# A change to a kernel

A Trainium2 kernel in Tile. Each change is traced through the code before it is run; then its result is given, and at the end why.

## The inputs

From the reference program:

~~~python
D_MODEL = 1024
BATCH = 1
SEQ = 256
DEPTH = 2
D_FF = 2816
FFN_RES_SCALE = 0.5
RMS_EPS = 1e-6
PLE_DIM = 256
QBLK = 128
A_HEADS = 8
A_KV_HEADS = 2
A_GROUP = A_HEADS // A_KV_HEADS
A_HEAD_DIM = 64
WINDOW = 128
B_HEADS = 8
B_Q_LORA = 256
B_KV_LORA = 128
B_NOPE_DIM = 64
B_ROPE_DIM = 32
B_V_DIM = 64
ROPE_THETA = 10000.0
C_HEADS = 16
C_HEAD_DIM = 64
FORGET_BIAS_CENTER = 3.0
N_EVEN = (DEPTH + 1) // 2
N_ODD = DEPTH // 2
EVEN_IN_SPLITS = (A_HEADS * A_HEAD_DIM, A_KV_HEADS * A_HEAD_DIM, A_KV_HEADS * A_HEAD_DIM, B_Q_LORA, B_KV_LORA, B_ROPE_DIM)
EVEN_IN_DIM = A_HEADS * A_HEAD_DIM + 2 * A_KV_HEADS * A_HEAD_DIM + B_Q_LORA + B_KV_LORA + B_ROPE_DIM
EVEN_MIX_DIM = A_HEADS * A_HEAD_DIM + B_HEADS * B_V_DIM
ODD_MIX_DIM = C_HEADS * C_HEAD_DIM
ODD_IN_DIM = 3 * ODD_MIX_DIM + C_HEADS
DEPTH_2 = 1
N_MEM = 256
EPS = 1e-6
NEG = -1e30
MOBA_HEADS = 8
MOBA_HD = 64
MOBA_WIDTH = MOBA_HEADS * MOBA_HD
MOBA_BLOCK = 256
MOBA_TOPK = 3
Q_CHUNK = 128
GMLP_GROUPS = 8
def setup_inputs(seed=0):
    out = dict(first_inputs(seed))
    for name, value in second_inputs(seed + 1).items():
        if name != "x":
            out[name + "_2"] = value
    return out
def setup_inputs(seed=0):
    import zlib
    import numpy as np
    out = dict(_drawn_inputs(seed))
    spreads = {}
    factors = {'ple_norm': 2.811,
     'ev_sinks': 3.7,
     'ev_cq_norm': 4.412,
     'ev_ckv_norm': 3.123,
     'norm_mix_g_2': 4.866,
     'gmlp_norm_g_2': 8.0,
     'norm_xa_g_2': 8.0,
     'norm_mem_g_2': 8.0,
     'norm_ffn_g_2': 30.88,
     'final_g_2': 31.968}
    for name, (base, spread) in spreads.items():
        noise = np.random.default_rng([zlib.crc32(name.encode()), seed]).standard_normal(out[name].shape)
        drawn = base * np.exp(spread * noise) if base else spread * noise
        out[name] = __import__('jax').numpy.asarray(drawn.astype(out[name].dtype))
    for name, factor in factors.items():
        out[name] = (out[name] * factor).astype(out[name].dtype)
    return out
~~~

## The kernel

This version passes the check below. Parts that the changes do not touch are left out, as marked.

~~~python
import numpy as np
import concourse.bass as bass
import concourse.tile as tile
from concourse import mybir
F = mybir.dt.float32
R = mybir.dt.float32r
I32 = mybir.dt.int32
U32 = mybir.dt.uint32
I16 = mybir.dt.int16
B16 = mybir.dt.bfloat16
H16 = mybir.dt.float16
AF = mybir.ActivationFunctionType
OP = mybir.AluOpType
AX = mybir.AxisListType
D = 1024
# ... lines 16 to 18 left out
EPS = 1e-6
# ... lines 20 to 50 left out
def close(units):
    out, wait = [], 0.0
    for u in units:
        if u.fn is None:
# ... lines 55 to 64 left out
class Body:
# ... lines 66 to 68 left out
    def sb(self, shape, dt, tag, bufs=1):
        return self.pool.tile(shape, dt, name=tag, tag=tag, bufs=bufs)
    def slot(self, tag, bufs, n, dt=F):
        return self.sb([128, n], dt, tag, bufs)
    def short(self, dt=F):
        return self.slot("s", 10, 512, dt)
    def ps(self, shape, tag):
        bufs = 2 if tag[0] == "a" else 1
        full = self.psum.tile([128, 512], F, name=tag, tag=tag, bufs=bufs)
        n = int(np.prod(shape[1:]))
        v = full[:shape[0], :n]
        if len(shape) == 3:
            v = v.rearrange("p (a b) -> p a b", a=shape[1])
        elif len(shape) == 4:
            v = v.rearrange("p (a b c) -> p a b c", a=shape[1], b=shape[2])
        return v
    def defer(self, fn, wait=0.0):
        self.pending.append((self.end + wait, fn))
    def mm3(self, out, xh, xl, wh, wl, start, stop):
        t = self.nc.tensor
        t.matmul(out, xh, wh, start=start, stop=False)
        t.matmul(out, xh, wl, start=False, stop=False)
        t.matmul(out, xl, wh, start=False, stop=stop)
    def lin(self, t, key, nk, cols, getx, tag, done, group=None):
        w = sum(c[1] for c in cols)
        per = group or max(1, PIECE // w)
        st = {}
        for k0 in range(0, nk, per):
            ks = list(range(k0, min(nk, k0 + per)))
            def fn(wv, ks=ks):
                if ks[0] == 0:
                    st["ps"] = self.ps([128, w], tag)
                for (wh, wl), k in zip(wv, ks):
                    xh, xl = getx(k)
                    self.mm3(st["ps"], xh, xl, wh, wl, k == 0, k == nk - 1)
                if ks[-1] == nk - 1:
                    self.defer(lambda: done(st["ps"]))
            yield Unit(fn, 3 * w * len(ks) / 2380.0, [(key, k, tuple(cols)) for k in ks])
    def lin2(self, t, key, nk, getx, tags, done, last_split=True):
        st = {}
        n = nk - 2 if last_split else nk
        for k in range(n):
            def fn(wv, k=k):
                if k == 0:
                    st[0], st[1] = self.ps([128, 512], tags[0]), self.ps([128, 512], tags[1])
                xh, xl = getx(k)
                for hf in range(2):
                    self.mm3(st[hf], xh, xl, wv[hf][0], wv[hf][1], k == 0, k == nk - 1)
                if k == nk - 1:
                    self.defer(lambda: (done(0, st[0]), done(1, st[1])))
            yield Unit(fn, 1.28, [(key, k, ((0, 512),)), (key, k, ((512, 512),))])
        if not last_split:
            return
        for hf in range(2):
            def fn(wv, hf=hf):
                if nk == 2:
                    st[hf] = self.ps([128, 512], tags[hf])
                for i, k in enumerate((nk - 2, nk - 1)):
                    xh, xl = getx(k)
# ... lines 128 to 158 stand in the diff
        for j in range(n):
            nc.tensor.transpose(tp[:, j, :], src[:, 128 * j:128 * j + 128], self.ident)
        if gain is None:
            if scale is None:
                nc.scalar.activation(dh, tp, AF.Copy)
                nc.vector.tensor_tensor(dl, tp, dh.bitcast(F), op=OP.subtract)
            else:
                nc.scalar.activation(dh, tp, AF.Copy, scale=scale)
                nc.vector.scalar_tensor_tensor(dl, tp, scale, dh.bitcast(F), op0=OP.mult, op1=OP.subtract)
        else:
            for j in range(n):
                nc.scalar.activation(dh[:, j, :], tp[:, j, :], AF.Copy, scale=gain[:, j:j + 1])
            for j in range(n):
                nc.vector.scalar_tensor_tensor(dl[:, j, :], tp[:, j, :], gain[:, j:j + 1],
                                               dh[:, j, :].bitcast(F), op0=OP.mult, op1=OP.subtract)
    def prime(self, fn):
        x = self.sb([128, 1], F, "prime")
# ... lines 176 to 189 stand in the diff
            def run(_):
                gains = self.gfin if name == "fin" else self.gcols
                s = self.h[t] if src is None else src(t)
                self.split_T(s[:, 512 * hf:512 * hf + 512], 4, self.xH[t][:, 4 * hf:4 * hf + 4, :],
                             self.xL[t][:, 4 * hf:4 * hf + 4, :], f"{tags[hf]}{t}",
# ... lines 195 to 203 stand in the diff
                self.prime(fn)
        if name in EARLY:
            yield Unit(part(0), 0.43, back=[(2, SOON[0]), (1, SOON[1])])
            yield Unit(part(1), 0.43, back=[(2, SOON[2])])
        else:
            yield gap(pre)
            yield Unit(part(0), 0.43)
            yield Unit(part(1), 0.43)
        yield Unit(stats, 0.0)
        yield gap(post)
    def ffn(self, t, key, normname):
        nc = self.nc
        yield from self.norm(t, normname, fn=None if key == "ffa0" else AF.Silu)
        act = {}
        aT = {}
        acc = {}
        def gu(c):
            def done(ps):
                w = self.short()
                sg = w[:, :256]
                nc.scalar.activation(sg, ps[:, :256], AF.Silu, scale=self.rs[t])
                act[c] = w[:, 256:512]
                nc.vector.scalar_tensor_tensor(act[c], ps[:, 256:], self.rs[t], sg, op0=OP.mult, op1=OP.mult)
            return list(self.lin(t, key + "gu", 8, [(256 * c, 256), (FF + 256 * c, 256)], self.getx(t), f"m{t}", done))
        def tr(c):
            w = cut(self.short(R), 128)
            aT[c] = w[:, :2], w[:, 2:]
            self.split_T(act.pop(c), 2, *aT[c], f"p{t}")
        def dn(c):
            last = c == NCH - 1
            for i in range(2):
                def fn(wv, i=i):
                    if c == 0 and i == 0:
                        acc[0], acc[1] = self.ps([128, 512], f"a{t}"), self.ps([128, 512], f"a{t}")
                    h, l = aT[c]
                    for j in range(2):
                        k, hf = (j, i) if last else (i, j)
                        self.mm3(acc[hf], h[:, k, :], l[:, k, :], wv[j][0], wv[j][1],
                                 c == 0 and k == 0, last and k == 1)
                    if last:
                        hs = self.h[t][:, 512 * i:512 * i + 512]
                        nc.vector.scalar_tensor_tensor(hs, acc[i], 0.5, hs, op0=OP.mult, op1=OP.add)
                if last:
                    b = [(key + "dn", 2 * c + j, ((512 * i, 512),)) for j in range(2)]
                else:
                    b = [(key + "dn", 2 * c + i, ((512 * j, 512),)) for j in range(2)]
                yield Unit(fn, 1.28, b)
        for c in range(NCH):
            us = gu(c)
            if c > 0:
# ... lines 254 to 272 left out
    def ple(self, t, i):
# ... lines 274 to 284 left out
        ns = list(self.norm(t, f"ple_norm{i}", tags="mp", half=True))
        yield ns[0]
        yield from self.lin2(t, f"plep{i}", 2, lambda k: (pp["H"][:, k, :], pp["L"][:, k, :]),
                             (f"a{t}", f"a{t}"), pdone)
        yield from ns[1:]
        def gdone(hf):
            def done(ps):
                th = self.sb([128, 512], F, "rope", 2)
                nc.scalar.activation(th, ps, AF.Tanh, scale=self.hr[t])
                nc.vector.scalar_tensor_tensor(th, th, 1.0, pp[hf], op0=OP.add, op1=OP.mult)
                hs = self.h[t][:, 512 * hf:512 * hf + 512]
                nc.vector.scalar_tensor_tensor(hs, th, 0.5, hs, op0=OP.mult, op1=OP.add)
            return done
        for hf in range(2):
            yield from self.lin(t, f"pleg{i}", 8, [(512 * hf, 512)], self.getx(t), f"{'mp'[hf]}{t}", gdone(hf))
    def attn(self, t, nh, nk, qk, v, hd, out, scale, mask, sink=None, cq=None, tags=("p", "m")):
# ... lines 301 to 306 left out
        def scores(g):
            def fn(_):
                s = [cut(self.short(), K) for _ in range(nk)]
                sm = self.sb([128, 6, 4], F, "sm", 4)
                mx, neg, den = sm[:, 0], sm[:, 1], sm[:, 2]
                for b in range(0, 4, hb):
# ... lines 313 to 317 left out
                    for j in range(b, b + hb):
                        m, o, i = mask(4 * g + j), s[j // hb][:, j % hb, :], ps[:, j - b, :]
                        if m is None:
                            m = self.mask[:, :128].unsqueeze(1).to_broadcast([128, nk, 128])
                            o, i = cut(o, 128), cut(i, 128)
                        nc.vector.tensor_tensor_reduce(
                            out=o, in0=i, in1=m, op0=OP.add, op1=OP.max, scale=scale, scalar=-3e38,
                            accum_out=mx[:, j:j + 1])
                    k = slice(b, b + hb)
                    if sink is not None:
                        nc.vector.tensor_tensor(mx[:, k], mx[:, k], sink(g)[:, k], op=OP.max)
                    if cq is not None:
                        nc.vector.tensor_tensor(sm[:, 3, k], mx[:, k], cq(g)[:, k], op=OP.add)
# ... lines 331 to 333 left out
                if sink is not None:
# ... lines 335 to 337 left out
        def exps(g, b):
            def fn(_):
                s, sm = st[g]
                neg, den = sm[:, 1], sm[:, 2]
                for j in range(b, b + hb):
                    e = s[j // hb][:, j % hb, :]
                    nc.scalar.activation(e, e, AF.Exp, bias=neg[:, j:j + 1], accum_out=den[:, j:j + 1])
                if sink is not None and b + hb == 4:
                    nc.scalar.activation(sm[:, 4], sm[:, 3], AF.Exp)
                    nc.gpsimd.tensor_tensor(den, den, sm[:, 4], op=OP.add)
# ... lines 348 to 356 left out
        def trans(g):
            def fn(_):
                s, _ = st[g]
                pT = []
                for i, b in enumerate(range(0, 4, hb)):
# ... lines 362 to 365 left out
                    p = self.sb([128, 512], F, "pTs", 4).rearrange("p (a b c) -> p a b c", a=hb, b=nk)
# ... lines 367 to 402 left out
            yield [W[g]]
            yield [T[g]]
            yield [P[g]]
    def outT(self, t, c0=0):
        return lambda c, n: (self.xH[t][:, c0 + c:c0 + c + n, :], self.xL[t][:, c0 + c:c0 + c + n, :])
    def rope(self, src, dst, t, cs, nh, half, eng):
        nc = self.nc
        s4 = src.rearrange("p n (u f) -> p n u f", u=2)
        d4 = dst.rearrange("p n (u f) -> p n u f", u=2)
        tmp = self.sb([128, 512], F, "rope", 2)
        t4 = tmp[:, :nh * 2 * half].rearrange("p (n u f) -> p n u f", n=nh, u=2)
        cb = cs[:, 0].unsqueeze(1).to_broadcast([128, nh, half])
        sb = cs[:, 1].unsqueeze(1).to_broadcast([128, nh, half])
        for u in range(2):
            eng.tensor_tensor(t4[:, :, u, :], s4[:, :, 1 - u, :], sb, op=OP.mult)
            nc.vector.tensor_tensor(d4[:, :, u, :], s4[:, :, u, :], cb, op=OP.mult)
        nc.vector.tensor_tensor(d4[:, :, 0, :], d4[:, :, 0, :], t4[:, :, 0, :], op=OP.subtract)
        nc.vector.tensor_tensor(d4[:, :, 1, :], d4[:, :, 1, :], t4[:, :, 1, :], op=OP.add)
    def heads_T(self, src, w, n, dst, tag):
        nc = self.nc
        tp = self.ps([128, n, 128], tag)
        for j in range(n):
            nc.tensor.transpose(tp[:w, j, :], src[:, j, :], self.ident)
        nc.scalar.activation(dst, tp[:w], AF.Copy)
    def residual(self, t):
        def done(hf, ps):
            hs = self.h[t][:, 512 * hf:512 * hf + 512]
            self.nc.vector.tensor_tensor(hs, ps, hs, op=OP.add)
        return done
    def even(self, t):
        nc = self.nc
        yield from self.norm(t, "mix_norm0")
        V = self.ev.setdefault(t, {})
        def e1(ps):
            V["kt"] = self.slot("KT", 2, 2048)
            V["vs"] = self.slot("V", 2, 1024)
            V["ex"] = self.slot("E", 2, 1024)
            V["c1"] = self.slot("C1", 2, 1040)
            V["c2"] = self.slot("C2", 2, 1040)
            V["kcatT"] = cut(V["kt"][:, :1024], 128)
            V["v"] = V["kt"][:, 1024:1536]
            V["akT"] = cut(V["kt"][:, 1536:1664], 128)
            V["av"] = V["kt"][:, 1664:1792]
            V["aqT"] = cut(V["vs"][:, :512], 128)
            V["e0"] = V["vs"][:, 512:928]
            V["aq"], V["qr"], V["ak"] = V["ex"][:, :512], V["ex"][:, 512:768], V["ex"][:, 768:896]
            V["qcat"], V["kcat"] = cut(V["c1"][:, :768], 96), cut(V["c2"][:, :768], 96)
            nc.scalar.activation(V["ak"], ps[:, :128], AF.Copy, scale=self.rs[t])
            nc.scalar.activation(V["av"], ps[:, 128:], AF.Copy, scale=self.rs[t])
# ... lines 452 to 461 stand in the diff
            nc.vector.tensor_copy(V["kcat"][:, :, 64:], kr.to_broadcast([128, 8, 32]))
        def e2(ps):
            nc.scalar.activation(V["aq"], ps, AF.Copy, scale=self.rs[t])
        def lora_T(_):
            V["lH"], V["lL"] = (cut(self.short(R)[:, :384], 128) for _ in range(2))
            self.split_T(V["e0"], 3, V["lH"], V["lL"], f"p{t}", gain=self.gcols[:, 96:99])
        def akT(_):
            self.heads_T(V["ak"].unsqueeze(1), 128, 1, V["akT"], f"a{t}")
        def uq0(ps):
            nc.scalar.activation(V["qcat"][:, :, :64], ps.rearrange("p (h d) -> p h d", h=8), AF.Copy, scale=V["rq"])
        def uq1(ps):
            qr = V["qr"]
            nc.scalar.activation(qr, ps, AF.Copy, scale=V["rq"])
            self.rope(qr.rearrange("p (h d) -> p h d", h=8), V["qcat"][:, :, 64:], t, self.csB[t], 8, 16, nc.vector)
        def aqT(_):
            self.heads_T(V["aq"].rearrange("p (n w) -> p n w", n=4), 128, 4, V["aqT"], f"p{t}")
        def kv(hf, ps):
            if hf == 0:
                nc.scalar.activation(V["kcat"][:, :, :64], ps.rearrange("p (h d) -> p h d", h=8), AF.Copy,
                                     scale=V["rkv"])
            else:
                nc.scalar.activation(V["v"], ps, AF.Copy, scale=V["rkv"])
        def aqk(h):
            g, j = divmod(h, 4)
            q = V["aqT"][64 * g:64 * g + 64, j, :]
            return q, [self.ev[c]["akT"][64 * g:64 * g + 64, 0, :] for c in range(t + 1)]
        a = list(self.attn(
            t, 8, t + 1, aqk, lambda h: [self.ev[c]["av"][:, 64 * (h // 4):64 * (h // 4) + 64] for c in range(t + 1)],
            64, self.outT(t), 0.125,
            mask=lambda h: self.alibi[:, h, 128 * (1 - t):], sink=lambda g: self.sinks[:, 4 * g:4 * g + 4],
            tags=("p", "a")))
        def catT(nm, hf):
            def fn(_):
                if nm == "qcat":
                    V["qcatT", hf] = cut(self.short(), 128)
                    d = V["qcatT", hf]
                else:
                    d = V["kcatT"][:, 4 * hf:4 * hf + 4, :]
                self.heads_T(V[nm][:, 4 * hf:4 * hf + 4, :], 96, 4, d[:96], f"{'pm'[nm == 'kcat']}{t}")
            return Unit(fn, 0.5)
        b = list(self.attn(
            t, 8, t + 1, lambda h: (V["qcatT", h // 4][:96, h % 4, :],
                                    [self.ev[c]["kcatT"][:96, h, :] for c in range(t + 1)]),
            lambda h: [self.ev[c]["v"][:, 64 * h:64 * h + 64] for c in range(t + 1)],
            64, self.outT(t, 4), 96.0 ** -0.5, mask=lambda h: self.mask[:, 128 * (1 - t):]))
        x = self.getx(t)
        def lx(k):
            return V["lH"][:, k], V["lL"][:, k]
        u1, u2, u0 = (list(self.lin(t, "ev_in", 8, [c], x, f"{tag}{t}", done)) for c, tag, done in
                      (((416, 256), "p", e1), ((672, 512), "m", e2), ((0, 416), "m", e0)))
# ... lines 512 to 519 left out
        cT = {(nm, hf): catT(nm, hf) for nm in ("qcat", "kcat") for hf in range(2)}
        cT["qcat", 0].deps.append((uq[1], 2.2))
        cT["kcat", 0].deps.append((ukv[0], 1.0))
        for hf in range(2):
# ... lines 524 to 531 left out
    def sb_later(self, V, key, shape, tag, bufs):
        def get():
            if key not in V:
                V[key] = self.sb(shape, F, tag, bufs)
            return V[key]
        return get
    def odd(self, t):
        nc = self.nc
        yield from self.norm(t, "mix_norm1")
        V = self.od.setdefault(t, {})
        def fdone(ps):
            w = self.sb([128, 5, 16], F, "fw")
            nc.vector.scalar_tensor_tensor(w[:, 0], ps, self.rs[t], self.bf, op0=OP.mult, op1=OP.add)
            nc.vector.scalar_tensor_tensor(w[:, 1], w[:, 0], -1.0, w[:, 0], op0=OP.mult, op1=OP.max)
            nc.scalar.activation(w[:, 2], w[:, 1], AF.Exp, scale=-1.0)
            nc.scalar.activation(w[:, 3], w[:, 2], AF.Ln, bias=1.0)
            V["lf"] = self.sb([128, 16], F, "lf", 2)
# ... lines 549 to 551 left out
        def cat(nm, hf, w):
            def done(ps):
                if hf == 0:
                    V[nm] = cut(self.slot("C1" if nm == "q" else "C2", 2, 1040), 65)
                    if nm == "q":
                        nc.gpsimd.memset(V[nm][:, :, 64:], -8.0)
                nc.scalar.activation(V[nm][:, 8 * hf:8 * hf + 8, :64], ps.rearrange("p (h d) -> p h d", h=8), AF.Copy,
                                     scale=self.rs[t])
            return done
        def vdone(hf):
            def done(ps):
                if hf == 0:
                    V["v"] = self.slot("V", 2, 1024)
                nc.scalar.activation(V["v"][:, 512 * hf:512 * hf + 512], ps, AF.Copy, scale=self.rs[t])
            return done
        def cum(_):
# ... lines 568 to 573 left out
            V["c"] = self.sb([128, 16], F, "fc", 2)
            nc.vector.tensor_copy(V["c"], ps)
            nc.vector.tensor_copy(V["k"][:, :, 64:], V["c"].unsqueeze(2))
        def catT(nm, g):
            def fn(_):
                if nm == "q":
                    V["qT", g] = cut(self.slot("qT", 4, 512), 128)
                    d = V["qT", g]
                else:
                    if g == 0:
                        V["kT"] = cut(self.slot("KT", 2, 2048), 128)
                    d = V["kT"][:, 4 * g:4 * g + 4, :]
                self.heads_T(V[nm][:, 4 * g:4 * g + 4, :], 65, 4, d[:65], f"p{t}")
            return Unit(fn, 0.5)
        def outs(c, n):
            if c >= 4:
                return self.xH[t][:, c:c + n, :], self.xL[t][:, c:c + n, :]
            if c == 0:
                w = cut(self.slot("ao", 2, 1024, R), 128)
                V["oH"], V["oL"] = w[:, :4], w[:, 4:]
            return V["oH"][:, c:c + n, :], V["oL"][:, c:c + n, :]
        def ox(k):
            return (V["oH"][:, k], V["oL"][:, k]) if k < 4 else (self.xH[t][:, k, :], self.xL[t][:, k, :])
        x = self.getx(t)
        k0, k1, q0, q1, v0, v1 = (list(self.lin(t, "od_in", 8, [(c, 512)], x, f"m{t}", done)) for c, done in
                                  ((1024, cat("k", 0, 65)), (1536, cat("k", 1, 65)), (0, cat("q", 0, 65)),
                                   (512, cat("q", 1, 65)), (2048, vdone(0)), (2560, vdone(1))))
        b = list(self.attn(
            t, 16, t + 1, lambda h: (V["qT", h // 4][:65, h % 4, :],
                                     [self.od[c]["kT"][:65, h, :] for c in range(t + 1)]),
            lambda h: [self.od[c]["v"][:, 64 * h:64 * h + 64] for c in range(t + 1)],
            64, outs, 0.125, mask=lambda h: self.mask[:, 128 * (1 - t):],
            cq=lambda g: V["c"][:, 4 * g:4 * g + 4], tags=("p", "a")))
        S0, S1, W0, T0, P0, S2, W1, T1, P1, S3, W2, T2, P2, W3, T3, P3 = b
        kT, qT = ([catT(nm, g) for g in range(4)] for nm in "kq")
        for g, S in enumerate((S0, S1, S2, S3)):
            S[0].deps += [(kT[g], 1.0), (qT[g], 1.0)]
        yield from k0
        yield Unit(cum, 0.1)
        yield from [*q0[:2], kT[0], *q0[2:], kT[1], *k1[:2], qT[0], k1[2], *S0, k1[3], qT[1], q1[0], *S1, *q1[1:3], kT[2], q1[3],
                    kT[3], v0[0], qT[2], *W0, v0[1], *S2, *v0[2:], *W1, v1[0], *T0, v1[1], *P0, v1[2], *T1, v1[3], *P1, qT[3],
                    *S3, *W2, *T2, *P2, *W3, *T3, *P3]
        yield gap(0.6)
        yield from self.lin2(t, "od_out", 8, ox, (f"a{t}", f"a{t}"), self.residual(t))
    def memkv(self, t):
        nc = self.nc
        V = self.xa.setdefault(t, {})
        gi = GAINS.index("norm_mem_g_2") * 8
        def load(_):
            V["mem"] = self.slot("C2", 2, 1040)[:, :1024]
            w = self.slot("C1", 2, 1040)
            V["kT"], V["v"] = cut(w[:, :512], 128), w[:, 512:1024]
# ... lines 626 to 634 stand in the diff
                             gain=self.gcols[:, gi + 4 * hf:gi + 4 * hf + 4])
            return fn
        def kdone(ps):
            V["kn"] = cut(self.sb([128, 512], F, "rope", 2), 128)
            nc.scalar.activation(V["kn"].rearrange("p a b -> p (a b)"), ps, AF.Copy, scale=V["rm"])
        def vdone(ps):
            nc.scalar.activation(V["v"], ps, AF.Copy, scale=V["rm"])
        def kT(_):
            self.heads_T(V["kn"], 128, 4, V["kT"], f"p{t}")
        def x(k):
            return tuple(m[:, k % 4, :] for m in V["m"][k // 4])
        return ([Unit(load, 0.0)], [Unit(stats, 0.0)], [Unit(half(0), 0.5), Unit(half(1), 0.5)],
                list(self.lin(t, "xa_kv", 8, [(0, 512)], x, f"m{t}", kdone)), Unit(kT, 0.5),
                list(self.lin(t, "xa_kv", 8, [(512, 512)], x, f"m{t}", vdone)))
    def fin1(self, t):
        nc = self.nc
        fin_g = {}
        def load(_):
            fin_g[0] = self.slot("E", 2, 1024)
# ... lines 654 to 666 stand in the diff
            nc.vector.tensor_scalar(self.h[t], self.h[t], fin_g["r"], None, op0=OP.mult)
        ns = list(self.norm(t, "fin"))
        return [Unit(load, 0.0)] + ns[:3] + [Unit(stats, 0.0)] + ns[4:], [Unit(scale, 0.0), self.mark(t, "fin1")]
    def mix2(self, t):
        nc = self.nc
        V = self.m2.setdefault(t, {})
        ns, late = self.fin1(t)
        yield from ns
        x = self.getx(t)
        def qk(nm):
            def done(ps):
                if nm == "k":
                    V["c1"], V["c2"] = self.slot("C1", 2, 1040), self.slot("C2", 2, 1040)
                    V["kt"], V["vs"] = self.slot("KT", 2, 2048), self.slot("V", 2, 1024)
                    V["ex"] = self.slot("E", 2, 1024)
                    V["kT"], V["v"], V["ga"] = cut(V["kt"][:, :512], 128), V["kt"][:, 512:1024], V["kt"][:, 1024:]
                    V["gb"], V["v_"], V["u"] = V["vs"], V["ex"][:, :512], V["ex"][:, 512:]
                    V["qT"] = cut(self.slot("qT", 4, 512), 128)
                w = V["c1" if nm == "q" else "c2"]
                raw = w[:, :512]
                nc.scalar.activation(raw, ps, AF.Copy, scale=self.rs[t])
                V[nm] = w[:, 512:1024]
                self.rope(raw.rearrange("p (h d) -> p h d", h=8), V[nm].rearrange("p (h d) -> p h d", h=8), t,
                          self.csM[t], 8, 32, nc.vector)
            return done
        def qkT(nm):
            def fn(_):
                self.heads_T(V[nm].rearrange("p (n w) -> p n w", n=4), 128, 4, V[nm + "T"], f"p{t}")
            return Unit(fn, 0.5)
        def vdone(ps):
            nc.scalar.activation(V["v"], ps, AF.Copy, scale=self.rs[t])
        def gelu(nm):
# ... lines 699 to 707 stand in the diff
        yield from late
        yield from ks[2:]
        yield from self.lin(t, "in2", 8, [(0, 512)], x, f"m{t}", qk("q"))
        def outs(c, n):
            if "oH" not in V:
                w = cut(self.slot("ao", 2, 1024, R), 128)
                V["oH"], V["oL"] = w[:, :4], w[:, 4:]
            return V["oH"][:, c:c + n], V["oL"][:, c:c + n]
        def mqk(h):
            o, j = divmod(h, 4)
            return V["qT"][64 * o:64 * o + 64, j, :], [self.m2[c]["kT"][64 * o:64 * o + 64, j, :] for c in range(t + 1)]
        a = list(self.attn(
            t, 8, t + 1, mqk, lambda h: [self.m2[c]["v"][:, 64 * h:64 * h + 64] for c in range(t + 1)],
            64, outs, 0.125, mask=lambda h: self.mask[:, 128 * (1 - t):], tags=("p", "a")))
        def sgu(_):
            ps = self.ps([128, 8, 64], f"a{t}")
            for g in range(8):
                nc.tensor.matmul(ps[:, g, :], self.wsT[:, g, :], V["v_"][:, 64 * g:64 * g + 64], start=True, stop=True)
            y = V["u"].rearrange("p (g d) -> p g d", g=8)
            z = cut(self.sb([128, 512], F, "rope", 2), 64)
            nc.vector.tensor_tensor(z, ps, self.bs.unsqueeze(2).to_broadcast([128, 8, 64]), op=OP.add)
            nc.vector.tensor_tensor(y, z, y, op=OP.mult)
        def gT(_):
            w = cut(self.slot("E", 2, 1024, R), 128)
            V["gH"], V["gL"] = w[:, :4], w[:, 4:]
            self.split_T(V["u"], 4, V["gH"], V["gL"], f"p{t}")
        def gate(nm, hf):
            def done(ps):
                nc.scalar.activation(V[nm][:, 512 * hf:512 * hf + 512], ps, AF.Tanh, scale=self.hr[t])
            return done
        def vnorm(_):
            nc.vector.scalar_tensor_tensor(V["v_"], V["v_"], V["rg"], self.gm_g, op0=OP.mult, op1=OP.mult)
        g = []
        for c0, dn in ((2048, gelu("v_")), (1536, gelu("u")), (1024, vdone), (2560, gate("ga", 0)), (3072, gate("ga", 1)),
                       (3584, gate("gb", 0)), (4096, gate("gb", 1))):
            g += list(self.lin(t, "in2", 8, [(c0, 512)], x, f"m{t}", dn))
        yield g[0]
        yield qkT("k")
        yield g[1]
        yield qkT("q")
        yield from g[2:7]
        yield Unit(vnorm, 0.0)
        yield from g[7:10]
        rest = g[10:]
        order = [a[0], 1, a[1], 1, a[2], 1, a[3], 2, a[4], 1, a[5], 1, a[6], 2, a[7], 3, [Unit(sgu, 0.86)], 3,
                 [Unit(gT, 0.43)]]
        for o in order:
            if isinstance(o, list):
                yield from o
# ... lines 757 to 760 left out
        def branch(nm):
            def done(hf, ps):
                gs = V[nm][:, 512 * hf:512 * hf + 512]
                nc.vector.scalar_tensor_tensor(gs, gs, 1.0, ps, op0=OP.add, op1=OP.mult)
                if nm == "gb":
                    ga = V["ga"][:, 512 * hf:512 * hf + 512]
                    nc.vector.tensor_tensor(ga, ga, gs, op=OP.add)
# ... lines 768 to 773 left out
        def fin(hf):
            def fn(_):
                self.split_T(V["ga"][:, 512 * hf:512 * hf + 512], 4, self.xH[t][:, 4 * hf:4 * hf + 4, :],
                             self.xL[t][:, 4 * hf:4 * hf + 4, :], f"{'pm'[hf]}{t}", scale=0.5)
# ... lines 778 to 789 left out
    def cross(self, t, mk, kT, mv):
        nc = self.nc
        V = self.xa[t]
        ns = list(self.norm(t, "norm_xa_g_2"))
        yield from mk
        yield from ns[1:4]
        def qdone(ps):
            w = self.slot("E", 2, 1024)
            V["q"], V["qT"] = cut(w[:, :512], 128), cut(w[:, 512:], 128)
            nc.scalar.activation(V["q"].rearrange("p a b -> p (a b)"), ps, AF.Copy, scale=self.rs[t])
# ... lines 800 to 896 left out
    def load_piece(self, p):
        n = len(self.pieces)
        if p < n:
            w, off = self.widths[p], self.offs[p]
            src = self.ap["ws"][off:off + 128 * w].rearrange("(p w) -> p w", w=w)
        else:
            w = PIECE
            kind, j = self.items[p - n]
            src = self.ap["wdn"][j] if kind == "D" else self.ap["wup"][:, j, :]
        raw = self.sb([128, PIECE], F, "raw", NRAW)[:, :w]
        self.nc.sync.dma_start(raw, src)
        self.raw[p] = raw
    def split(self, p):
# ... lines 910 to 913 left out
        src = self.raw.pop(p)
        w = src.shape[-1]
        h, l = (self.slot(f"w{x}{self.slots[p]}", 1, PIECE, R)[:, :w] for x in "HL")
        nc.scalar.activation(h, src, AF.Copy)
        d = w - self.share
        nc.vector.tensor_tensor(l[:, :d], src[:, :d], h[:, :d].bitcast(F), op=OP.subtract)
        if self.share:
            nc.gpsimd.tensor_tensor(l[:, d:], src[:, d:], h[:, d:].bitcast(F), op=OP.subtract)
# ... lines 922 to 926 left out
    def run_units(self, units):
# ... lines 928 to 931 left out
        for t in range(2):
            n, last = [0] * (len(units[t]) + 1), len(self.pieces)
            n[-1] = last
            for i in range(len(units[t]) - 1, -1, -1):
                if units[t][i].piece is not None:
# ... lines 937 to 948 left out
        def start(t):
# ... lines 950 to 953 left out
            if u.piece is not None:
# ... lines 955 to 971 left out
        while pos[0] < len(units[0]) or pos[1] < len(units[1]):
# ... lines 973 to 980 left out
            if u.piece is not None:
# ... lines 982 to 998 left out
    def peer_q(self, t):
        nc = self.nc
        V = self.pe.setdefault(t, {})
        gi = GAINS.index("norm_ffn_g_2") * 8
        def xn(_):
            V["xn"] = [self.short() for _ in range(2)]
            for hf in range(2):
                nc.gpsimd.tensor_scalar(V["xn"][hf], self.h[t][:, 512 * hf:512 * hf + 512], self.rs[t], None,
# ... lines 1007 to 1013 left out
        def qdone(c):
            def done(ps):
                V["q", c] = cut(self.slot("qT", 4, 512), 128)
                nc.scalar.activation(V["q", c], cut(ps, 128), AF.Copy, scale=self.rs[t])
# ... lines 1018 to 1077 left out
    def peer_sel(self, t):
        nc = self.nc
        V = self.pe[t]
        def cand(_):
# ... lines 1082 to 1089 left out
            for a in range(8):
                n = PAIRS[a]
                for eng, d, x in ((nc.vector, V["c"], v), (nc.gpsimd, V["e"], f)):
                    eng.tensor_tensor(d[:, :, o:o + n], x[:, :, 1, :n],
                                      x[:, :, 0, a:a + 1].to_broadcast([128, 8, n]), op=OP.add)
                o += n
            for eng, d, x in ((nc.vector, V["c"], v), (nc.gpsimd, V["e"], f)):
                eng.tensor_tensor(d[:, :, o:], x[:, :, 0, 8:], x[:, :, 1, 0:1].to_broadcast([128, 8, 8]), op=OP.add)
            w = self.slot("V", 2, 1024)
            names = ["tv", "tp", "tf", "ex", "es", "ei", "i1"]
            for i, nm in enumerate(names):
                V[nm] = w[:, 128 * i:128 * i + 128]
# ... lines 1102 to 1130 left out
        def fin(_):
            ei, i1 = V["ei"].bitcast(I32), V["i1"].bitcast(I32)
# ... lines 1133 to 1141 left out
        def finT(_):
            ps = self.ps([128, 3, 128], f"p{t}")
            for j, nm in enumerate(("tf", "es", "ex")):
                nc.tensor.transpose(ps[:, j, :], V[nm], self.ident)
# ... lines 1146 to 1224 left out
        nc.vector.tensor_tensor(l, ca, h.bitcast(F), op=OP.subtract)
        self.ca[j] = h, l
    def experts(self):
# ... lines 1228 to 1258 left out
                    u.end = max(x for x, c in zip(free, u.cost) if c)
                    us.pop(0).fn(None)
                    moved = True
        for m, (kind, j) in enumerate(self.items):
            self.share = SHARE if any(bg) else 0
            if m == DAHEAD - 1:
                now = 1e6
                while any(bg):
                    now += 20.0
                    background(now)
                for i in range(2):
                    self.prep(i)
            if kind == "U":
                if j == 0:
                    y = {(t, hf): self.ps([128, 512], f"a{t}") for t in range(2) for hf in range(2)}
                if j + 2 < 128:
                    self.prep(j + 2)
                if j == 100:
                    self.fin_g = self.slot("E", 2, 1024)
                    self.row(self.fin_g, "final_g_2", 1024)
            self.prefetch(n0 + m, n0 + m)
            wh, wl = self.hl.pop(n0 + m)
            if kind == "D":
                if j % 2 == 0:
                    if not room:
                        tag, bufs, n = ring[nring % len(ring)]
                        w = cut(self.slot(tag, bufs, n)[:, :n // 512 * 512], 512)
                        room = [w[:, i] for i in range(n // 512)]
                        nring += 1
                    pair = room.pop(0)
                    self.act[j], self.act[j + 1] = pair[:, :256], pair[:, 256:]
                    ps = self.ps([128, 2, 256], f"m{j // 2 % 2}")
                for k in range(8):
                    c = slice(128 * k, 128 * k + 128)
                    xh, xl = (x[:, k].rearrange("p a b -> p (a b)") for x in (self.xjH, self.xjL))
                    nc.tensor.matmul(ps[:, j % 2, :], wh[:, c], xh, start=k == 0, stop=False)
                    nc.tensor.matmul(ps[:, j % 2, :], wh[:, c], xl, start=False, stop=False)
                    nc.tensor.matmul(ps[:, j % 2, :], wl[:, c], xh, start=False, stop=k == 7)
            else:
                held[j] = self.ca.pop(j), wh, wl
                def up(t, j, hf):
                    (ch, cl), wh, wl = held[j]
                    c, d = slice(128 * t, 128 * t + 128), slice(512 * hf, 512 * hf + 512)
                    self.mm3(y[t, hf], ch[:, c], cl[:, c], wh[:, d], wl[:, d], j == 0, j == 127)
                for t in range(2 if j < 128 - NP else 1):
                    for hf in range(2):
                        up(t, j, hf)
                if j < 128 - NP:
                    held.pop(j)
# ... lines 1308 to 1320 stand in the diff
                nc.scalar.activation(cut(pair, 256), ps, AF.Gelu_apprx_tanh)
            if any(bg):
                background(2.6 * (m + 1))
                filled = m
            elif 0 not in self.cb and m >= filled + 3:
                self.load_coef(0)
    def finish(self, t, hf, y):
        nc = self.nc
        if hf == 0:
            self.fin[t] = self.slot("ao", 2, 1024), self.sb([128, 2], F, "ss2", 2), self.sb([128, 1], F, "rf", 2)
        w, ss, _ = self.fin[t]
# ... lines 1332 to 1345 stand in the diff
        for hf in range(2):
            c = slice(512 * hf, 512 * hf + 512)
            if t == 1 and hf == 0:
                nc.vector.tensor_scalar(w[:, c], w[:, c], r, None, op0=OP.mult)
            else:
                nc.scalar.activation(w[:, c], w[:, c], AF.Copy, scale=r)
            nc.sync.dma_start(self.ap["out"][128 * t:128 * t + 128, c], w[:, c])
    def constants(self):
        nc, ap = self.nc, self.ap
        def load(name, shape, src=None, bufs=1):
            x = self.sb(shape, F, "c_" + name, bufs)
            nc.sync.dma_start(x, ap[name] if src is None else src)
            return x
        def bc(name, n):
            a = ap[name]
            return load(name, [128, n], bass.AP(tensor=a.tensor, offset=a.offset, ap=[[0, 128], [1, n]]))
        self.ident = load("ident", [128, 128])
        self.gcols = load("gcols", [128, 107])
        self.prime(AF.Silu)
        self.h = {}
        for t in range(2):
            self.h[t] = self.sb([128, 1024], F, f"h{t}")
            for hf in range(2):
                c = slice(512 * hf, 512 * hf + 512)
                nc.sync.dma_start(self.h[t][:, c], ap["x"][128 * t:128 * t + 128, c])
            self.load_piece(t)
        self.next_load = 2
        self.load, self.bc = load, bc
        self.share = 0
        self.xjH, self.xjL = (self.sb([128, 8, 2, 128], R, n) for n in ("xH", "xL"))
        for t in range(2):
            self.xH[t], self.xL[t] = self.xjH[:, :, t, :], self.xjL[:, :, t, :]
    def late_constants(self):
        load, bc, ap = self.load, self.bc, self.ap
        self.mask = load("mask", [128, 256])
        self.alibi = self.slot("stage", 1, 2048).rearrange("p (a b) -> p a b", a=8)
        self.nc.sync.dma_start(self.alibi, ap["alibi"])
        self.csB = [self.sb([128, 2, 16], F, f"csB{t}") for t in range(2)]
        self.csM = [self.sb([128, 2, 32], F, f"csM{t}") for t in range(2)]
        for t in range(2):
            self.nc.sync.dma_start(self.csB[t], ap["csB"][t])
            self.nc.sync.dma_start(self.csM[t], ap["csM"][t])
        self.sinks = bc("ev_sinks", 8)
        self.bf = bc("od_b_f", 16)
        self.triu = load("triu", [128, 128])
        self.iota = load("iota", [128, 128])
        self.bs = load("bsT", [128, 8])
        self.gfin = self.sb([128, 8], F, "gfin")
        gi = GAINS.index("norm_mix_g_2") * 8
# ... lines 1395 to 1408 left out
    def build(self, units, experts=True):
        tc = self.tc
        self.xH, self.xL, self.rs, self.hr, self.pp = {}, {}, {}, {}, {}
        self.raw, self.hl, self.next_load, self.next_split = {}, {}, 0, 0
        with tc.tile_pool(name="sb", bufs=1) as self.pool, \
# ... lines 1414 to 1485 left out
def kernel(**inputs):
# ... lines 1487 to 1490 left out
    with tile.TileContext(nc) as tc:
# ... lines 1492 to 1497 left out
        for n, a in arrays.items():
            ap[n[3:-5]] = nc.dram_tensor(n, a.shape, F, kind="ExternalInput").ap()
# ... lines 1500 to 1503 left out
~~~

## The check

Each version is built for the chip and then run in the instruction-level simulator with its race detector on. The run must end, and the outputs must be finite and agree with the reference within bounds. A version can fail by a data race, a semaphore race, a deadlock, NaN or inf, wrong values, a read of memory that it has not written, or a refusal by the build. The simulator fills memory that was never written with NaN and refuses most reads of bytes that still belong to an earlier tile. Tile gives a tile its slot at its first write; tiles of one tag take their slots in the order in which the code first writes them, while other ready work may be reordered; a deadlock over slots is found when the kernel is built.

## Change 1, to the kernel above

~~~diff
--- before.py
+++ after.py
@@ -128,31 +128,15 @@
                     self.mm3(st[hf], xh, xl, wv[i][0], wv[i][1], k == 0, k == nk - 1)
                 self.defer(lambda: done(hf, st[hf]))
             yield Unit(fn, 1.28, [(key, nk - 2, ((512 * hf, 512),)), (key, nk - 1, ((512 * hf, 512),))])
-    def rsqrt(self, ss, n, out, g=None):
-        g = g or self.nc.gpsimd
+    def rsqrt(self, ms, out):
+        v = self.nc.vector
+        n = ms.shape[-1]
         w = self.sb([128, 4], F, "rsq", 3)
-        g.tensor_scalar(w[:, 0:1], ss, 1.0 / n, EPS, op0=OP.mult, op1=OP.add)
-        g.tensor_scalar(w[:, 2:3].bitcast(I32), w[:, 0:1].bitcast(I32), -0.5, float(0x5F3759DF),
-                        op0=OP.mult, op1=OP.add)
-        g.tensor_scalar(w[:, 1:2], w[:, 0:1], -0.5, None, op0=OP.mult)
-        y = w[:, 2:3]
-        for i in range(3):
-            g.tensor_scalar(w[:, 3:4], y, y, w[:, 1:2], op0=OP.mult, op1=OP.mult)
-            z = out if i == 2 else w[:, 2:3]
-            g.tensor_scalar(z, w[:, 3:4], 1.5, y, op0=OP.add, op1=OP.mult)
-    def rsqrt2(self, ss, ns, out):
-        g = self.nc.gpsimd
-        w = self.sb([128, 8], F, "rsq2", 2)
-        v, xh, u = w[:, 0:2], w[:, 2:4], w[:, 4:6]
-        for i in range(2):
-            g.tensor_scalar(v[:, i:i + 1], ss[:, i:i + 1], 1.0 / ns[i], EPS, op0=OP.mult, op1=OP.add)
-        g.tensor_scalar(out.bitcast(I32), v.bitcast(I32), -0.5, float(0x5F3759DF), op0=OP.mult, op1=OP.add)
-        g.tensor_scalar(xh, v, -0.5, None, op0=OP.mult)
-        for i in range(3):
-            g.tensor_tensor(u, out, out, op=OP.mult)
-            g.tensor_tensor(u, u, xh, op=OP.mult)
-            g.tensor_scalar(u, u, 1.5, None, op0=OP.add)
-            g.tensor_tensor(out, out, u, op=OP.mult)
+        y, z = w[:, :n], w[:, 2:2 + n]
+        v.tensor_scalar(y, ms, EPS, -0.5, op0=OP.add, op1=OP.mult)
+        v.scalar_tensor_tensor(z, ms, EPS, y, op0=OP.add, op1=OP.mult)
+        v.scalar_tensor_tensor(z, z, -0.5, y, op0=OP.mult, op1=OP.mult)
+        v.scalar_tensor_tensor(out, z, 1.5, y, op0=OP.add, op1=OP.mult)
     def split_T(self, src, n, dh, dl, tag, gain=None, scale=None):
         nc = self.nc
         tp = self.ps([128, n, 128], tag)
@@ -176,14 +160,14 @@
         self.nc.scalar.activation(x, self.ident[:, :1], fn)
     def getx(self, t):
         return lambda k: (self.xH[t][:, k, :], self.xL[t][:, k, :])
-    def sumsq(self, src, n, ss=None):
+    def meansq(self, src, n, ss=None, of=None):
         ss = self.sb([128, 1], F, "ss", 4) if ss is None else ss
         self.nc.scalar.activation(self.slot("junk", 1, 512).bitcast(mybir.dt.bfloat16)[:, :n], src, AF.Square,
-                                  accum_out=ss)
+                                  scale=(of or n) ** -0.5, accum_out=ss)
         return ss
     def half_rs(self, t):
         self.hr[t] = self.sb([128, 1], F, "hrs", 2)
-        self.nc.gpsimd.tensor_scalar(self.hr[t], self.rs[t], 0.5, None, op0=OP.mult)
+        self.nc.vector.tensor_scalar(self.hr[t], self.rs[t], 0.5, None, op0=OP.mult)
     def norm(self, t, name, src=None, rname="rs", pre=PRE, post=POST, tags="pa", fn=None, half=False):
         gi = 0 if name == "fin" else GAINS.index(name) * 8
         def part(hf):
@@ -195,9 +179,9 @@
                              gain=gains[:, gi + 4 * hf:gi + 4 * hf + 4])
             return run
         def stats(_):
-            ss = self.sumsq(self.h[t] if src is None else src(t), 1024)
+            ss = self.meansq(self.h[t] if src is None else src(t), 1024)
             self.rs[t] = self.sb([128, 1], F, f"{rname}{t}", 2)
-            self.rsqrt(ss, 1024, self.rs[t])
+            self.rsqrt(ss, self.rs[t])
             if half:
                 self.half_rs(t)
             if fn is not None and t == 0:
@@ -452,10 +436,10 @@
         def e0(ps):
             nc.scalar.activation(V["e0"], ps, AF.Copy, scale=self.rs[t])
             ss = self.sb([128, 2], F, "ss2", 2)
-            self.sumsq(V["e0"][:, :256], 256, ss[:, 0:1])
-            self.sumsq(V["e0"][:, 256:384], 128, ss[:, 1:2])
+            self.meansq(V["e0"][:, :256], 256, ss[:, 0:1])
+            self.meansq(V["e0"][:, 256:384], 128, ss[:, 1:2])
             r = self.sb([128, 2], F, "rqkv", 2)
-            self.rsqrt2(ss, (256, 128), r)
+            self.rsqrt(ss, r)
             V["rq"], V["rkv"] = r[:, 0:1], r[:, 1:2]
             kr = V["vs"][:, 928:960].unsqueeze(1)
             self.rope(V["e0"][:, 384:416].unsqueeze(1), kr, t, self.csB[t], 1, 16, nc.vector)
@@ -626,9 +610,9 @@
             nc.sync.dma_start(V["mem"], self.ap["mem_2"][128 * t:128 * t + 128, :])
         def stats(_):
             V["m"] = [[cut(self.short(R), 128) for _ in range(2)] for _ in range(2)]
-            ss = self.sumsq(V["mem"], 1024)
+            ss = self.meansq(V["mem"], 1024)
             V["rm"] = self.sb([128, 1], F, "rm", 2)
-            self.rsqrt(ss, 1024, V["rm"])
+            self.rsqrt(ss, V["rm"])
         def half(hf):
             def fn(_):
                 self.split_T(V["mem"][:, 512 * hf:512 * hf + 512], 4, *V["m"][hf], f"{'pm'[hf]}{t}",
@@ -654,13 +638,13 @@
             self.row(fin_g[0], "final_norm", 1024)
         def stats(_):
             r, q = self.sb([128, 1], F, "rf", 2), self.sb([128, 1], F, "rg", 2)
-            self.rsqrt(self.sumsq(self.h[t], 1024), 1024, r)
+            self.rsqrt(self.meansq(self.h[t], 1024), r)
             nc.vector.tensor_tensor(self.h[t], self.h[t], fin_g[0], op=OP.mult)
-            ss = self.sumsq(self.h[t], 1024)
+            ss = self.meansq(self.h[t], 1024)
             self.rs[t] = self.sb([128, 1], F, f"rs{t}", 2)
-            nc.gpsimd.tensor_scalar(ss, ss, r, r, op0=OP.mult, op1=OP.mult)
-            self.rsqrt(ss, 1024, q)
-            nc.gpsimd.tensor_tensor(self.rs[t], q, r, op=OP.mult)
+            nc.vector.tensor_scalar(ss, ss, r, r, op0=OP.mult, op1=OP.mult)
+            self.rsqrt(ss, q)
+            nc.vector.tensor_tensor(self.rs[t], q, r, op=OP.mult)
             self.half_rs(t)
             fin_g["r"] = r
         def scale(_):
@@ -699,9 +683,9 @@
             def done(ps):
                 nc.scalar.activation(V[nm], ps, AF.Gelu_apprx_tanh, scale=self.rs[t])
                 if nm == "v_":
-                    ss = self.sumsq(V[nm], 512)
+                    ss = self.meansq(V[nm], 512)
                     V["rg"] = self.sb([128, 1], F, "rg", 2)
-                    self.rsqrt(ss, 512, V["rg"])
+                    self.rsqrt(ss, V["rg"])
             return done
         ks = list(self.lin(t, "in2", 8, [(512, 512)], x, f"m{t}", qk("k")))
         yield from ks[:2]
@@ -1308,13 +1292,13 @@
                 if j == 127:
                     for hf in range(2):
                         self.finish(0, hf, y)
-                    self.finish_r(0, nc.gpsimd)
+                    self.finish_r(0)
                     for hf in range(2):
                         for i in range(128 - NP, 128):
                             up(1, i, hf)
                         self.finish(1, hf, y)
                     self.finish_out(0)
-                    self.finish_r(1, nc.vector)
+                    self.finish_r(1)
                     self.finish_out(1)
             self.prefetch(n0 + m + AHEAD, n0 + m + 1)
             if kind == "D" and j % 2 == 1:
@@ -1332,14 +1316,14 @@
         c = slice(512 * hf, 512 * hf + 512)
         h = self.h[t][:, c]
         nc.vector.tensor_tensor(h, y[t, hf], h, op=OP.add)
-        self.sumsq(h, 512, ss[:, hf:hf + 1])
+        self.meansq(h, 512, ss[:, hf:hf + 1], 1024)
         nc.gpsimd.tensor_tensor(w[:, c], h, self.fin_g[:, c], op=OP.mult)
         if hf == 1:
             self.on_mark(t, "peer")
-    def finish_r(self, t, eng):
+    def finish_r(self, t):
         w, ss, r = self.fin[t]
-        eng.tensor_tensor(ss[:, 0:1], ss[:, 0:1], ss[:, 1:2], op=OP.add)
-        self.rsqrt(ss[:, 0:1], 1024, r, eng)
+        self.nc.vector.tensor_tensor(ss[:, 0:1], ss[:, 0:1], ss[:, 1:2], op=OP.add)
+        self.rsqrt(ss[:, 0:1], r)
     def finish_out(self, t):
         nc = self.nc
         w, _, r = self.fin[t]
~~~

### Trace

1. The hunks in order.
- `rsqrt`/`rsqrt2` on gpsimd become one `rsqrt(ms, out)` on VectorE. Tag "rsq" ([128,4], 3 bufs) stays and tag "rsq2" goes.
- `sumsq` becomes `meansq`, with an activation `scale=(of or n) ** -0.5`. Tags "ss" and "junk" are unchanged.
- `half_rs` moves to VectorE.
- `norm.stats` takes the new calls.
- `even.e0` passes a two-column `ss` and `r` to `rsqrt`.
- `memkv.stats` and `fin1.stats` take the new calls, and two gpsimd ops in `fin1` move to VectorE.
- `gelu` for "v_" takes the new calls.
- `finish` passes `of=1024`, and `finish_r` loses its engine argument.

2. `meansq`. ScalarE computes `func(scale*in + bias)` and then sums into the accumulator. With scale 1024**-0.5 = 0.03125, each square is x²/1024, so the sum over 1024 columns is the mean square. For `e0` the scales are 256**-0.5 = 0.0625 and 128**-0.5 = 0.0884, which matches the old `(256, 128)`. In `finish`, each half covers 512 columns with `of=1024`. The two halves add to the mean over 1024, and `finish_r` adds them before `rsqrt`. The junk slot is 512 floats viewed as bf16, so 1024 elements, and `[:, :1024]` fits exactly. This hunk delivers ms correctly.

3. Shapes in the new `rsqrt`. `n = ms.shape[-1]` is 1 for all callers but `e0`, where it is 2. `y = w[:, :n]` is columns 0..n-1 and `z = w[:, 2:2 + n]` is columns 2..2+n-1. At n=2 these are columns 0-1 and 2-3 of the 4-column tile, so they are disjoint and in bounds. Every byte of y and z read is written first: y by the first instruction and z by the second. Reads of `ms` follow the accumulator output of the Square, and that order is one Tile generates.

4. Operand legality. All four are VectorE ops on SBUF fp32 tensors with immediates. `scalar_tensor_tensor(z, z, -0.5, y, ...)` is in place with the same access pattern for input and output. Both SBUF inputs start at partition 0, so the two-quadrant hang of VectorE does not arise. Does the chain of dependent VectorE ops risk stale reads? The Trainium skill on the vector engine says that the DRAIN does not make a same-engine read-after-write safe. Under Tile each dependency is tracked from the access history and gets its semaphore, so nothing in these lines is left unordered.

5. Arithmetic of the new `rsqrt`, with v = ms + EPS.
   First line: `v.tensor_scalar(y, ms, EPS, -0.5, op0=OP.add, op1=OP.mult)`. It gives y = (ms + EPS) * (-0.5) = -v/2.
   Second: `v.scalar_tensor_tensor(z, ms, EPS, y, op0=OP.add, op1=OP.mult)`, so z = v * y = -v²/2.
   Third: `(z, z, -0.5, y, mult, mult)`, so z = (v²/4) * (-v/2) = -v³/8.
   Fourth: `(out, z, 1.5, y, add, mult)`, so out = (1.5 - v³/8) * (-v/2).

6. Is that 1/sqrt(v) under some reading? Lines two to four are a Newton step y(1.5 - 0.5 v y²), which refines a y that is already near v**-0.5. The seed here is a product, -v/2, and no bit trick or power stands on any line. The removed code had a seed, `float(0x5F3759DF)` on the int32 view, and three iterations. The new code has one iteration and a linear seed.
   Numbers: v = 1 gives y = -0.5, z = -0.125, out = 1.375 * (-0.5) = -0.6875, where 1 is wanted. v = 0.25 gives y = -0.125, z = -0.00195, out = -0.187, where 2 is wanted. v = 2 gives y = -1, z = -1, out = -0.5, where 0.707 is wanted. v = 4 gives y = -2, z = -8, out = 13, where 0.5 is wanted. For moderate v up to about 2.29 the sign is wrong as well as the size.

7. Does a later line undo it? `norm` hands `self.rs[t]` straight to activations, such as `AF.Silu, scale=self.rs[t]` in `ffn` and `AF.Copy, scale=self.rs[t]` in `even`. A negative rs flips the Silu argument, which is not a symmetric function. The last use, `finish_out`, multiplies the output by r from `finish_r(t)`, so the result itself carries the wrong factor. No compensation appears in the printed lines.

8. Could it turn to inf or NaN instead? With v below about 2.29 the value out stays below 1 in magnitude, and the attention softmax subtracts its maximum. For v well above 4, out grows like v⁴/16. A chain of such layers could overflow, since v³ leaves fp32 near v = 7e12. The scales of the base draws are not printed. For activations near unit mean square, the wrong factor is smaller than the right one and damps the branch, so the residual stream tends to stay moderate. Overflow is possible but not established.

9. Remaining hunks. `half_rs` reads `self.rs[t]`, written just before it by VectorE. In `fin1`, `ss*r*r` is in place with two [128,1] fp32 scalars of one dtype, which is legal, and `rs = q*r` follows. `finish_r(0)` and `finish_r(1)` match the new signature. In `e0`, V["rq"] and V["rkv"] slice `r` as before, and both columns are written by the fourth instruction. Removing "rsq2" frees space. No printed caller of `sumsq` or `rsqrt2` remains. Moving work from gpsimd to VectorE adds no slot beyond "rsq", whose tile is written and finished within each call. `e0` now takes an "rsq" slot that it did not take before, released after four short ops, so no cycle over slots forms.

10. Weighing. Memory, ordering, slots and legality close on every changed place. The arithmetic fault of step 5 acts on every norm of every token, on any schedule, and reaches the output through `finish_out`. The expected outcome is a run that ends with finite but plainly wrong numbers. Overflow to inf along the residual stream is the lesser possibility.

Verdict before the run: it gives wrong values (chance of passing: 2 in 100).

### Result

The version produced NaN or inf.

~~~text
NonfiniteError: rsq_9306 has 1 nonfinite elements, 0.78125%
~~~

## Trying a fix

Steps 5 and 6 found this fault. One element in 128, 0.78125%, of the "rsq" tile is nonfinite: likely the cubic z in one partition, the lesser outcome of step 8. The repair must supply the missing inverse-root seed, inside the shared `rsqrt`.

~~~diff
--- before.py
+++ after.py
@@ -132,10 +132,12 @@
         v = self.nc.vector
         n = ms.shape[-1]
-        w = self.sb([128, 4], F, "rsq", 3)
-        y, z = w[:, :n], w[:, 2:2 + n]
-        v.tensor_scalar(y, ms, EPS, -0.5, op0=OP.add, op1=OP.mult)
-        v.scalar_tensor_tensor(z, ms, EPS, y, op0=OP.add, op1=OP.mult)
-        v.scalar_tensor_tensor(z, z, -0.5, y, op0=OP.mult, op1=OP.mult)
-        v.scalar_tensor_tensor(out, z, 1.5, y, op0=OP.add, op1=OP.mult)
+        w = self.sb([128, 8], F, "rsq", 3)
+        y, z, x = w[:, :n], w[:, 2:2 + n], w[:, 4:4 + n]
+        v.tensor_scalar(x, ms, EPS, None, op0=OP.add)
+        v.tensor_scalar(y.bitcast(I32), x.bitcast(I32), -0.5, float(0x5F3759DF), op0=OP.mult, op1=OP.add)
+        for i in range(3):
+            v.scalar_tensor_tensor(z, x, -0.5, y, op0=OP.mult, op1=OP.mult)
+            v.tensor_tensor(z, z, y, op=OP.mult)
+            v.scalar_tensor_tensor(out if i == 2 else y, z, 1.5, y, op0=OP.add, op1=OP.mult)
     def split_T(self, src, n, dh, dl, tag, gain=None, scale=None):
         nc = self.nc
~~~

The int32 seed is the one the passing kernel already ran on VectorE through `finish_r(1, nc.vector)`, and three steps of y(1.5 - 0.5xy²) restore its accuracy for one or two columns. The three ranges are disjoint within eight columns. The wider "rsq" tile adds at most 48 bytes per partition, while the removed "rsq2" held 64. The remaining risk is a second fault hidden in the moved instructions or in left-out callers. Chance of passing: 92 in 100.

The patched version passed the check.

The run confirms that a bit seed with three steps removes the nonfinite values and agrees with the reference, for one column and for two. It does not show which call overflowed, and the patched version was not run on a chip. The whole "rsq" tile of change 1 holds 512 elements, so 0.78125% is one element of a single 128-element column, not of the tile; that points to a one-column call rather than the two-column call in `e0`. The patch cures the fault and keeps `meansq`, VectorE and the shared `rsqrt`. It gives up the four-instruction form for eleven instructions. The printed lines show no other place to mend.

## Why change 1 failed

The rule that decides the case is the code's own arithmetic: a Newton step refines a seed near v**-0.5 and cannot make one. Before the change, the line with `float(0x5F3759DF)` supplied that seed and three steps refined it.

The growth turned wrong values into nonfinite ones. `fin1` is one short path: its `tensor_scalar(ss, ss, r, r, ...)` forms about v⁹/256 if ss is near v, and the next z overflows once v is near 54.

The Trainium skill gives VectorE fp32 compute, so a chip would also compute wrong values.

The trace in hindsight. Steps 5 to 7 found the faulty formula, and their sample values recount correctly. The miss is in step 8: "the wrong factor is smaller than the right one and damps the branch, so the residual stream tends to stay moderate". That took v near 1, though v = 4 in step 6 already gave 13 where 0.5 is wanted. One large row is enough.

The printed `fin1` squares r before a second `rsqrt`. Following v⁴/16 through those two norms would have shown that a row with v near 54 can overflow there, so overflow could not be set aside. Step 10 repeated the assumption as "the lesser possibility".

Step 8 also misplaced the limit. The code never forms v³ alone: the third line overflows near 1.4e13, not 7e12, and out overflows earlier, near 8.6e9. The input activations are not printed, so the row and the call stay unpinned. Step 9 called the `fin1` operands legal but did not recompute their size.

To carry over. When a changed normalisation formula is wrong, work out its growth for large inputs and feed it through the next norm before choosing between wrong values and overflow. Check a Newton step for a seed near the root.
